# A change to a kernel

A Trainium2 kernel in raw Bass. Each change is traced through the code before it is run; then its result is given, and at the end why.

## The inputs

From the reference program:

~~~python
D_MODEL = 1024
BATCH = 1
SEQ = 256
DEPTH = 2
CTX_LEN = 256
GRID_W = 64
N_BRANCH = 4
BRANCH_W = D_MODEL // 2
RET_HEADS = 4
RET_DH = BRANCH_W // RET_HEADS
RET_CHUNK = 128
SC_KERNEL = 3
CF_KERNEL = 31
ATT_HEADS = 8
ATT_KV_HEADS = 2
ATT_DH = BRANCH_W // ATT_HEADS
ATT_KV_W = ATT_KV_HEADS * ATT_DH
ATT_BLOCK = 128
WINDOW = 128
ROPE_BASE = 10000.0
ROPE_AXIS_FREQS = ATT_DH // 4
EPS = 1e-6
NEG_INF = -1e30
IN_NAMES = ('ret_q', 'ret_k', 'ret_v', 'ret_z',
            'sc_b', 'sc_c', 'sc_x', 'sc_z',
            'cf_glu', 'cf_z',
            'att_q', 'att_k', 'att_v', 'att_z',
            'merge_gates')
IN_SIZES = (BRANCH_W, BRANCH_W, BRANCH_W, BRANCH_W,
            BRANCH_W, BRANCH_W, BRANCH_W, BRANCH_W,
            2 * BRANCH_W, BRANCH_W,
            BRANCH_W, ATT_KV_W, ATT_KV_W, BRANCH_W,
            N_BRANCH * D_MODEL)
IN_TOTAL = sum(IN_SIZES)
N_MIXERS = 2
N_A = (DEPTH + 1) // 2
N_B = DEPTH // 2
D_RNN = D_MODEL
RG_BLOCKS = 4
def setup_inputs(seed=0):
    out = dict(first_inputs(seed))
    for name, value in second_inputs(seed + 1).items():
        if name != "x":
            out[name + "_2"] = value
    return out
def setup_inputs(seed=0):
    import zlib
    import numpy as np
    out = dict(_drawn_inputs(seed))
    spreads = {}
    factors = {'cf_conv_b': 6.894,
     'cf_ln_b': 8.0,
     'att_sink': 8.0,
     'ffn_conv_b_2': 7.082,
     'rg_conv_b_2': 4.303,
     'rg_ba_2': 48.635,
     'rg_bx_2': 22.341,
     'gla_b_alpha_2': 8.0}
    for name, (base, spread) in spreads.items():
        noise = np.random.default_rng([zlib.crc32(name.encode()), seed]).standard_normal(out[name].shape)
        drawn = base * np.exp(spread * noise) if base else spread * noise
        out[name] = jnp.asarray(drawn.astype(out[name].dtype))
    for name, factor in factors.items():
        out[name] = (out[name] * factor).astype(out[name].dtype)
    return out
~~~

## The kernel

This version passes the check below. Parts that the changes do not touch are left out, as marked.

~~~python
from contextlib import ExitStack
import numpy as np
import concourse.bass as bass
from concourse import mybir
F32 = mybir.dt.float32
F32R = mybir.dt.float32r
ACT = mybir.ActivationFunctionType
ALU = mybir.AluOpType
AX_X = mybir.AxisListType.X
P = 128
D = 1024
KT = D // P
S = 256
ST = S // P
BW = 512
BT = BW // P
HEADS = 4
# ... lines 18 to 20 left out
SC_K, CF_K, FF_K, RG_K = 3, 31, 3, 4
# ... lines 22 to 33 left out
PLAIN = 2
# ... lines 35 to 40 left out
OFF = 48
# ... lines 42 to 45 left out
IN_COL = dict(ret_q=0, ret_k=512, ret_v=1024, ret_z=1536, sc_b=2048, sc_c=2560, sc_x=3072, sc_z=3584,
              cf_a=4096, cf_g=4608, cf_z=5120, att_q=5632, att_kv=6144, att_z=6400, gates=6912)
BRANCHES = dict(ret=0, sc=1, cf=2, att=3)
MERGE_ORDER = ("sc", "ret", "att", "cf")
PARAMS = dict(norm_w=2 * 8, gn_w=2 * 4, sc_w=2 * 4 * SC_K, cf_w=2 * 4 * CF_K, cf_b=2 * 4, ln_w=2 * 4, ln_b=2 * 4,
              sink=2 * 8, b_mod=2 * 24, fin_w=8, decay=16, lam=8, c_vec=24,
              ada_b=2 * 48, norm_g=2 * 4 * 8, ff_w=2 * FF_K * 44, ff_b=2 * 44,
              rg_w=RG_K * 8, rg_b=8, rg_ba=8, rg_bx=8, gla_b=4, gla_g=2, gla_z=8 * 16)
TABLES = dict(ident=P, ones=P, k_pos=4, eps=1, eps2=1, turn=P, band=2 * P, cos=S, sin=S, ahead=2 * S, behind=2 * S, q_pos=2 * S)
# ... lines 55 to 57 left out
FIRST_SLABS = (("sc_c", 0), ("sc_x", 0), ("sc_c", 256))
# ... lines 59 to 62 left out
def offsets(sizes):
    at, out = 0, {}
    for name, n in sizes.items():
        out[name] = (at, n)
        at += n
    return out, at
PARAM_AT, N_PARAM = offsets(PARAMS)
TABLE_AT, N_TABLE = offsets(TABLES)
class Steps:
    def __init__(self, sem, known):
        self.sem, self.known, self.n, self.now = sem, known, 0, {}
    def does(self, *names):
        self.n += 1
        for name in names:
            assert name not in self.now, name
            self.now[name] = self.n
        return self.sem, 1
    def did(self, name):
        if name in self.now:
            return self.sem, self.now[name]
        return self.sem, (self.known[name] if self.known is not None else 1)
def program(nc, io, counts):
    ctx = ExitStack()
    with ctx:
        def sbuf(name, cols, dtype=F32):
# ... lines 88 to 97 stand in the diff
                    return e.did("emptied " + name)
            return vector.sem, 1
        def used(slab):
            for e in (vector, tensor):
                if "used " + slab in (e.known or {}):
                    return e.did("used " + slab)
            return vector.sem, 1
        slab_landed = [sem(f"slab_landed{i}") for i in range(RING)]
        mod_landed = [sem(f"mod_landed{i}") for i in range(MOD_SLOTS)]
        params_landed, early_landed, tables_landed = sem("params_landed"), sem("early_landed"), sem("tables_landed")
        start_landed = [sem(f"start_landed{i}") for i in range(2 * PAIRS)]
        c_rows_landed, shapes_landed = sem("c_rows_landed"), sem("shapes_landed")
        x_landed, late_landed, out_landed = [sem(f"x_landed{i}") for i in range(2)], sem("late_landed"), sem("out_landed")
        fin_landed = sem("fin_landed")
        ring = [sbuf(f"ring{i}", SLAB) for i in range(RING)]
        params, tables = sbuf("params", N_PARAM), sbuf("tables", N_TABLE)
        xT = sbuf("xT", KT * 2 * S)[:].rearrange("p (t s) -> p t s", t=KT)
        h_parts = [sbuf(n, KT * (2 * S + 16), F32R)[:].rearrange("p (t s) -> p t s", t=KT) for n in ("h_hi", "h_lo")]
        h_flat = [h.rearrange("p t s -> p (t s)") for h in h_parts]
        def tiles_of(h, cols):
            return h[:, OFF:OFF + KT * cols].rearrange("p (t s) -> p t s", t=KT)
        h_hi, h_lo = (tiles_of(h, 2 * S) for h in h_flat)
        g_hi, g_lo = (tiles_of(h, S + 64)[:, :, 0:LATE_N] for h in h_flat)
        x_hi, x_lo = (tiles_of(h, S) for h in h_flat)
        y_hi, y_lo = (h[:, KT * (S + 16):KT * (2 * S + 16)].rearrange("p (t s) -> p t s", t=KT) for h in h_flat)
# ... lines 123 to 129 left out
        def param(name, *dims):
            at, n = PARAM_AT[name]
            ap = params[:, at:at + n]
# ... lines 133 to 139 left out
        def table(name):
            at, n = TABLE_AT[name]
            return tables[:, at:at + n]
        ident, ones, turn = table("ident"), table("ones"), table("turn")
        ones_pp = ones
        eps = table("eps")
        shapes_at = TABLE_AT["cos"][0]
        shapes = tables[:, shapes_at:shapes_at + 2 * D]
        c_rows = shapes.rearrange("p (v n) -> p v n", v=2)
        at = TABLE_AT["ahead"][0]
        level = tables[:, at:at + LATE]
        gla_a = tables[0:16, at + LATE:at + LATE + 512]
# ... lines 152 to 155 left out
        def carve(at, *dims):
            n = int(np.prod(dims))
            assert at + n <= arena_cols, (at, dims)
            ap = arena[:, at:at + n]
# ... lines 160 to 168 left out
        k_wt = [carve(1024 * i, ST, HEADS, P) for i in range(2)]
# ... lines 170 to 174 left out
        att_q = carve(12544, BT, 2 * S)
        z_sil = dict(ret=carve(8448, BT, 2 * S), att=carve(10496, BT, 2 * S), cf=carve(12544, BT, 2 * S))
        merged = carve(8448, KT, 2 * S)
        att_k, att_ks = carve(14592, 2 * S), carve(15104, 2 * S)
        att_v = carve(15616, 2 * ST, P)
        state = carve(16128, HEADS, 2, P)
        branch = dict(ret=ret_o, sc=s_br, cf=f_br, att=att_o)
        def merged_part(l, lo, k):
            if l:
                at = (0, 6400)[k // 4] + OFF + 2 * S * (k % 4) + S * lo
                return arena_r[:, at:at + S]
            if k < 6:
                at = (0, 2304, 6400)[k // 2] + 4 * S * (k % 2) + 2 * S * lo
                return arena_r[:, at:at + 2 * S]
            return (both_lo if lo else both_hi)[:, k, :]
        def parts_of(at):
            return arena_r[:, at:at + BT * 2 * S].rearrange("p (t s) -> p t s", t=BT)
# ... lines 192 to 197 left out
        branch_lo = dict(ret=parts_of(6400), sc=parts_of(2304), cf=parts_of(4352), att=parts_of(0))
        def branch_part(l, lo, b, t):
            if l:
                at = 16704 + OFF + 2 * S * t + S * lo
                return arena_r[:, at:at + S]
# ... lines 203 to 245 left out
        expo_at = stat2, stat
# ... lines 247 to 255 left out
        log_g = small[:, 224:240].rearrange("p (l d h) -> p l d h", l=2, d=2)
# ... lines 257 to 332 left out
        def unit_parts(u):
            n, half, _, _, rows = w_units[u]
# ... lines 335 to 338 left out
        def section(l, name, i, run):
            tiles = (f"att_k {l}", f"att_v {l}") if name == "att_kv" else [f"{name} {l}.{2 * i + j}" for j in range(2)]
            split_cols(f"w {name} {l}.{i}", tiles, io["w_in"][l], IN_COL[name] + 256 * i, run)
        def split_until(tile):
            i = unit_of[tile]
            u = i
            for v in range(i + 1, min(i + AHEAD + 1, len(w_units))):
                if w_units[v][2] != "rg late" or w_units[i][2] == "rg late":
                    u = v
            return u
# ... lines 349 to 372 left out
        for l in range(2):
# ... lines 374 to 380 left out
            for a in ("ret_q", "ret_k", "ret_v", "att_q"):
# ... lines 382 to 443 left out
        def side_tiles(l):
# ... lines 445 to 447 left out
            first, mid = (2, (1, 3)) if l == 0 else (2 * BT, (1,))
            rest = names[first + len(mid):]
# ... lines 450 to 453 left out
            return names[:first], dict(zip(mid, names[first:])), in_step
        def start_slot(p):
            return carve(4 * P * KT * p, KT, 4 * P)
        slab_of = {name: n for n, (name, _, _) in enumerate(stream)}
# ... lines 458 to 462 left out
        block = ctx.enter_context(nc.Block())
        @block.tensor
        def _(pe):
            state_ = dict(bank=0, layer=0)
# ... lines 467 to 479 left out
            def keep_clock(n):
# ... lines 481 to 483 left out
                for _ in range(n):
# ... lines 485 to 588 left out
            def start_group(first, second, third, ready):
# ... lines 590 to 597 left out
                def two_units(k):
                    ready(k)
                    products(first, k)
# ... lines 601 to 629 left out
            for l in range(2):
# ... lines 631 to 677 left out
                for n in range(BT):
                    project(f"att_q {l}.{n}", nx)
                    if n == 0:
                        turn_tokens(f"ret_v {l}.{BT - 1}", act_t[(BT - 1) % 2], 2 * ST)
                project(f"att_k {l}", 2 * S)
                project(f"att_v {l}", 2 * S)
                first, in_ret, in_step = side_tiles(l)
                for name in first:
                    project(name, nx)
                    if name == first[0]:
                        turn_tokens(f"att_v {l}", act_t[0], 2 * ST)
                for t in range(ST):
                    out = open_bank(f"kT {l}.{t}")
                    for hd in range(HEADS):
# ... lines 692 to 694 left out
                for t in range(BT + 1):
                    src = att_q[:, t, 0:S] if t < BT else att_k[:, 0:S]
                    pe.wait_ge(*scalar.did(f"att_q {l}.{t}" if t < BT else f"att_k {l}"))
                    out = open_bank(f"turn {l}.{t}")
                    pe.matmul(out[:, 0:S], turn, src, start=True, stop=True)\
                        .then_inc(*tensor.does(f"filled turn {l}.{t}"))
                units = [(hd, g) for hd in range(HEADS) for g in groups]
# ... lines 702 to 728 left out
                for hd in range(HEADS):
# ... lines 730 to 745 left out
                def att_scores(i):
                    g, t, q = att[i]
                    keys = 0 if g == 0 else S
                    for s in range(2):
                        name = f"as {l}.{i}.{s}"
                        rows = slice(64 * s, 64 * s + 64)
                        k_src = att_k if s == t // 2 else att_ks
                        out = open_bank(name)
                        pe.matmul(out[:, 0:2 * S - keys], att_q[rows, t, S * g + P * q:S * g + P * q + P],
                                  k_src[rows, keys:2 * S], start=True, stop=True)\
                            .then_inc(*tensor.does("filled " + name))
                def att_turn(i):
                    g, t, q = att[i]
                    for s in range(2):
                        name = f"at {l}.{i}.{s}"
# ... lines 761 to 791 left out
                pe.wait_ge(*vector.did(f"att_q roped {l}.{BT - 1}"))
# ... lines 793 to 810 left out
                def heads_turned():
                    for hd in range(HEADS):
# ... lines 813 to 823 left out
                for b in MERGE_ORDER:
                    ahead = bool(l) and b == MERGE_ORDER[0]
                    for n in range(EARLY_GATES, KT if ahead else 0):
# ... lines 827 to 830 left out
                    for i in range(4):
                        for j in range(0 if ahead else 2):
# ... lines 833 to 899 left out
            def rows_out(tag, c, groups, part, ready=None, between=None):
                outs = [open_bank(f"rows {tag}.{c}.{t}") for t in range(ST)]
                first, last = groups[0][0][1][0], groups[-1][-1][1][-1]
                for group in groups:
                    for t in range(ST):
                        for name, ks in group:
                            if t == 0:
                                unit(name)
                            for i, k in enumerate(ks):
                                if ready and t == 0:
                                    ready(k)
                                m = row_products(outs[t][:, 0:2 * S], name, i, part, t, k, k == first, k == last)
# ... lines 912 to 918 left out
            def row_units(name, slabs):
                tiles = [k for at, n in slabs for k in range(at, at + n)]
# ... lines 921 to 1070 left out
        @block.sync
        def _(sp):
            sp.dma_start(params[:], io["params"]).then_inc(params_landed, 16)
            sp.dma_start(tables[:, 0:EARLY], io["tables"][:, 0:EARLY]).then_inc(early_landed, 16)
            def start_slabs(p):
                for h in range(2):
                    at = 2 * P * KT * (2 * p + h)
                    sp.dma_start(arena[:, at:at + 2 * P * KT], io["w_start"][2 * p + h]).then_inc(start_landed[2 * p + h], 16)
# ... lines 1079 to 1083 left out
            def mod_blocks(l, pair, half):
                free = tensor.did(f"filled mod cols {PAIRS - 1}") if l == IN_STAGE else vector.did(f"branch {l}.cf.{BT - 1}")
# ... lines 1086 to 1097 left out
            for n, (name, src, _) in enumerate(stream):
                if name == "w rgo 0":
                    sp.wait_ge(*vector.did(f"expo 1.{HEADS - 1}"))
                    sp.wait_ge(*scalar.did(f"q_dec 1.{HEADS - 1}"))
# ... lines 1102 to 1111 left out
                if n == 4:
                    sp.dma_start(shapes, io["tables"][:, shapes_at:]).then_inc(shapes_landed, 16)
                if name == "w cf_z 0.0":
                    sp.wait_ge(*vector.did(f"expo 0.{HEADS - 1}"))
                    sp.wait_ge(*scalar.did(f"q_dec 0.{HEADS - 1}"))
                    sp.dma_start(shapes, io["c_rows"][:, 0:2 * D]).then_inc(c_rows_landed, 16)
                if name == "w sc_c 1.0":
                    sp.wait_ge(*vector.did("mod 1.23"))
                    sp.dma_start(shapes, io["tables"][:, shapes_at:]).then_inc(shapes_landed, 16)
# ... lines 1121 to 1130 left out
                due += [(n, IN_STAGE, i, None) for i, at in enumerate(IN_AT) if at == n]
# ... lines 1132 to 1141 left out
        @block.scalar
        def _(act):
            def evacuate(name, dst, func=ACT.Copy, also=(), last=True, **kw):
# ... lines 1145 to 1151 left out
            fed = dict(n=0)
            def split_to(last):
                while fed["n"] <= last:
                    u = fed["n"]
                    act.wait_ge(*landed(w_units[u][0]))
                    if u >= PARTS:
                        act.wait_ge(*tensor.did(f"used unit {u - PARTS}"))
                    src, hi, _ = unit_parts(u)
                    nc.scalar.activation(hi, src, ACT.Copy)\
                        .then_inc(*scalar.does(f"hi {u}"))
                    fed["n"] += 1
            def first_units(tile):
                split_to(unit_of[tile] + PARTS - 1)
            def late_parts(name, src, ready, gain, hi, k):
                act.wait_ge(*ready)
                nc.scalar.activation(hi[:, k, 2:LATE_N], src, ACT.Identity, scale=gain).then_inc(*scalar.does(f"hi {name}.{k}"))
            def shift_high(name, hi, shift):
                nc.scalar.activation(hi[:, :, 0:2], shift.unsqueeze(2).broadcast_to([P, KT, 2]), ACT.Copy)\
# ... lines 1170 to 1180 left out
            def projected(name, dst, func=ACT.Copy, also=(), **kw):
                split_to(split_until(name))
# ... lines 1183 to 1193 left out
            warmed = dict(n=0)
# ... lines 1195 to 1198 left out
            def deviation(name, n, count):
                evacuate(name, stat[:, 0:n], ACT.Sqrt, [f"dev {name}"], scale=1.0 / count, bias=eps)
# ... lines 1201 to 1226 left out
            at = PARAM_AT["decay"][0]
            nc.scalar.activation(lp[0], params[:, at:at + 24], ACT.Abs).then_inc(*scalar.does("lp abs"))
            act.wait_ge(*scalar.did("lp abs"))
            nc.scalar.activation(lp[1], lp[0], ACT.Exp, scale=-1.0).then_inc(*scalar.does("lp exp"))
# ... lines 1231 to 1236 left out
            for l in range(2):
# ... lines 1238 to 1249 left out
                if l:
                    act.wait_ge(shapes_landed, 32)
                def first_out(kind, n, late):
                    name = f"{kind} {l}.{n}"
                    freed, to, func, late_func = ("cx", 0, ACT.Copy, ACT.Identity) if kind == "sc_c" \
                        else ("u", 2, ACT.Sigmoid, ACT.Sigmoid)
                    if l == 0:
                        split_to(split_until(name))
# ... lines 1258 to 1271 left out
                else:
# ... lines 1273 to 1276 left out
                    for i, name in enumerate(first_tiles(1)):
                        kind, n = name.split(" ")[0], int(name.split(".")[1])
                        if i >= LATE_IN:
                            split_to(split_until(name))
# ... lines 1281 to 1286 left out
                    split_to(split_until("ret_q 1.0"))
# ... lines 1288 to 1290 left out
                for n in range(BT):
                    projected(f"ret_k {l}.{n}", ret_k[:, n, :], also=[f"ret_k {l}.{n}"], scale=K_SCALE)
# ... lines 1293 to 1296 left out
                    projected(f"ret_v {l}.{n}", act_t[n % 2][:], also=[f"rows ret_v {l}.{n}"])
                    if n:
                        turned_v(n - 1)
                for n in range(BT):
                    projected(f"att_q {l}.{n}", att_q[:, n, 0:nx], also=[f"att_q {l}.{n}"])
                    if n == 0:
                        turned_v(BT - 1)
                projected(f"att_k {l}", att_k, also=[f"att_k {l}"])
                projected(f"att_v {l}", act_t[0][:], also=[f"rows att_v {l}"])
                split_to(split_until(f"sc_b {l}.0"))
                evacuate(f"turned att_v {l}", att_v, also=[f"att_v {l}"])
                first, in_ret, in_step = side_tiles(l)
                def decay(hd):
                    act.wait_ge(*vector.did(f"expo {l}.{hd}"))
                    nc.scalar.activation(act_t[2 + hd % 2][:], expo_at[hd % 2][:], ACT.Exp)\
                        .then_inc(*scalar.does(f"decay {l}.{hd}"))
                def side_out(name):
                    split_to(split_until(name))
                    if name.startswith("gate"):
                        n = int(name.split(".")[-1])
                        evacuate(name, early_gate(n), also=[f"gate raw {l}.{n}"])
                        return
                    a, n = name.split("_z ")[0], int(name.split(".")[1])
                    if a in z_sil:
                        evacuate(name, z_part(l, a, n), also=[f"{a}_z raw {l}.{n}"])
                for name in first:
# ... lines 1323 to 1332 stand in the diff
                for hd in range(HEADS):
                    evacuate(f"state {l}.{hd}", state[:, hd, :, :], also=[f"state {l}.{hd}"])
                units = [(hd, g) for hd in range(HEADS) for g in groups]
                def ret_evacuate(hd, g):
                    evacuate(f"ro {l}.{hd}.{g}", ret_o[:, hd, S * g:S * g + S], also=[f"ret_o {l}.{hd}.{g}"])
                for n, (hd, g) in enumerate(units):
                    if n in in_ret:
                        side_out(in_ret[n])
                    if g == 0:
                        if hd >= 2:
                            act.wait_ge(*vector.did(f"q_wt {l}.{hd - 2}"))
                        for d in range(2):
                            a = nc.scalar.activation(act_t[hd % 2][:, S * d:S * d + S],
                                                     table("q_pos")[:, S * d:S * d + S], ACT.Exp,
                                                     scale=log_g[:, l, d, hd:hd + 1])
                        a.then_inc(*scalar.does(f"q_dec {l}.{hd}"))
                        if hd >= 2:
                            decay(hd)
                    if n:
                        ret_evacuate(*units[n - 1])
                ret_evacuate(*units[-1])
                att = [(g, t, q) for g in groups for t in range(BT) for q in range(ST)]
                def att_turned(i):
                    nb = 4 - 2 * att[i][0]
                    for s in range(2):
                        if i >= 1:
                            act.wait_ge(*tensor.did(f"filled ao {l}.{i - 1}"))
                        evacuate(f"at {l}.{i}.{s}", act_t[2 + s][:, 0:P * nb], also=[f"att_t {l}.{i}.{s}"])
                for i in range(len(att) + 1):
                    if i < len(att):
# ... lines 1363 to 1366 left out
                        for s in range(2):
# ... lines 1368 to 1370 left out
                            nc.scalar.activation(exps[o + s][:, 0:n], bank(name)[:, 0:n], ACT.Exp, scale=ATT_SCALE,
# ... lines 1372 to 1383 left out
                def high_parts(b):
                    for t in range(BT):
                        act.wait_ge(*vector.did(f"branch {l}.{b}.{t}"))
                        nc.scalar.activation(branch_part(l, 0, b, t), branch[b][:, t, 0:nx], ACT.Copy)\
# ... lines 1388 to 1391 left out
                split_to(split_until(f"gate {l}.{MERGE_ORDER[0]}.{EARLY_GATES - 1}" if l else f"att_z {l}.{BT - 1}"))
# ... lines 1393 to 1397 left out
                for hd in range(HEADS):
# ... lines 1399 to 1401 left out
                gates("cf", range(2))
                act.wait_ge(*vector.did(f"gq {l}.{HEADS - 1}"))
                nc.scalar.activation(head_stats[2], head_stats[1], ACT.Sqrt, scale=1.0 / P, bias=eps)\
                    .then_inc(*scalar.does(f"dev gv {l}"))
                def heads_stored():
                    for hd in range(HEADS):
                        evacuate(f"gt {l}.{hd}", ret_o[:, hd, 0:nx], ACT.Identity, [f"gn {l}.{hd}"],
                                 scale=param("gn_w", 2)[:, l, hd:hd + 1])
# ... lines 1410 to 1414 left out
                gates("cf", range(2, BT))
# ... lines 1416 to 1424 left out
                def conformer_silus():
                    for n in range(BT):
                        act.wait_ge(*vector.did(f"ln {l}.{n}"))
                        nc.scalar.activation(f_br[:, n, 0:nx], f_br[:, n, 0:nx], ACT.Silu,
                                             scale=param("ln_w", 2)[:, l, n:n + 1], bias=param("ln_b", 2)[:, l, n:n + 1])\
# ... lines 1430 to 1438 left out
                def merged_high(k):
                    act.wait_ge(*vector.did(f"merged {l}.{MERGE_ORDER[-1]}.{k}"))
                    nc.scalar.activation(merged_part(l, 0, k), merged_tile(l, k), ACT.Copy)\
                        .then_inc(*scalar.does(f"hi merged {l}.{k}"))
                m = 0
                if l:
# ... lines 1445 to 1447 left out
                    for n in range(EARLY_GATES, KT):
                        split_to(split_until(f"gate {l}.{MERGE_ORDER[0]}.{n}"))
                        evacuate(f"gate {l}.{MERGE_ORDER[0]}.{n}", gate_at(l, n), ACT.Sigmoid, [f"gate {l}.{n}"])
                    for n in range(KT):
                        split_to(split_until(f"br {l}.{MERGE_ORDER[0]}.{n}"))
# ... lines 1453 to 1457 left out
                for b in MERGE_ORDER[1 if l else 0:]:
# ... lines 1459 to 1461 left out
                    for n in range(KT):
                        split_to(split_until(f"gate {l}.{b}.{n}"))
# ... lines 1464 to 1469 left out
                        if n % 2 and (b != MERGE_ORDER[-1] or n < KT - 1):
                            split_to(split_until(f"br {l}.{b}.{n}"))
# ... lines 1472 to 1483 left out
                for n in range(KT + 1):
                    if n < KT:
                        split_to(split_until(f"out {l}.{n}"))
                    if n:
# ... lines 1488 to 1492 left out
                        else:
                            late_parts("x2", xT[:, k, 0:S], vector.did(f"x out 1.{k}"), fin_gain[:, k:k + 1], g_hi, k)
                            square_tile("n2 0", S, k, xT[:, k, 0:S], vector.did(f"x out 1.{k}"),
                                        lambda i: vector.did(f"added n2 0.{max(i, 1)}"), scale=fin_root[:, k:k + 1])
                if l == 0:
                    split_to(split_until("sc_c 1.0"))
                    deviation("n1 1", 2 * S, D)
                else:
                    split_to(split_until("rgx 0"))
                    evacuate("n2 0", stat[:, 0:S], ACT.Sqrt, ["dev n2 0"], scale=1.0 / D, bias=table("eps2"))
# ... lines 1503 to 1514 left out
            def root(dst, src, bias, ready, name):
                for r in ready:
                    act.wait_ge(*r)
                nc.scalar.activation(dst, src, ACT.Sqrt, scale=1.0 / D, bias=bias).then_inc(*scalar.does(name))
# ... lines 1519 to 1525 left out
            def gain_diag(tag, n):
                l, q = gain_of[tag]
                nc.scalar.activation(row_diag[:, P * n:P * n + P], ident, ACT.Identity,
                                     scale=gain2[l][:, q, n:n + 1])\
# ... lines 1530 to 1532 left out
            def boundary(tag, name, first, gain, factors, shift):
# ... lines 1534 to 1536 left out
                split_to(unit_of[first])
                x_sum(tag, 0)
                split_to(unit_of[first] + 1)
                split_to(unit_of[first] + 2)
# ... lines 1541 to 1546 left out
                def with_gain(k):
                    act.wait_ge(*tensor.did(f"filled {name} turned {k // 2}"))
                    nc.scalar.activation(pair_tile(k), bank(f"{name} turned {k // 2}")[:, S * (k % 2):S * (k % 2) + S],
                                         ACT.Identity, scale=factors[:, k:k + 1])\
# ... lines 1551 to 1560 left out
            def high_tile(tag, src, ready, n):
                act.wait_ge(*vector.did(f"{ready} {n}"))
                nc.scalar.activation(y_hi[:, n, :], src[:, n, :], ACT.Copy).then_inc(*scalar.does(f"hi {tag}.{n}"))
            def ffn(l):
                fw, fb = param("ff_w", 2, FF_K), param("ff_b", 2)
                m = 0
                for i in range(11):
                    for nm in ("ffg", "ffv"):
                        for j in range(2):
# ... lines 1570 to 1572 left out
                            split_to(split_until(name))
                            if m >= 4:
                                act.wait_ge(*vector.did(f"ff_free {l}.{m - 4}"))
                            evacuate(name, act_t[m % 4][:, 0:S], ACT.Identity, [f"tap {name}"], last=False,
                                     scale=fw[:, l, FF_K - 1, c:c + 1], bias=fb[:, l, c:c + 1])
# ... lines 1578 to 1590 left out
                    if l == 0 and i == KT:
                        act.wait_ge(*vector.did("x fin.1.1"))
                        nc.scalar.activation(z_hi, param("gla_z", KT), ACT.Copy).then_inc(*scalar.does("z hi"))
# ... lines 1594 to 1611 left out
            def ff_high(l, n):
                act.wait_ge(*vector.did(f"ff_act {l}.{n}"))
                nc.scalar.activation(ff_part(0, n), ff_act[:, n, :], ACT.Copy).then_inc(*scalar.does(f"hi ff {l}.{n}"))
            rw, rb = param("rg_w", RG_K), param("rg_b")
            act.wait_ge(*vector.did("xb z"))
            for n in range(KT):
# ... lines 1618 to 1620 left out
                nc.scalar.activation(xc[:, n, :], xb_pad[:, n, 0:S], ACT.Identity, scale=rw[:, 0, n:n + 1],
# ... lines 1622 to 1631 left out
            for h in range(2):
                act.wait_ge(*vector.did(f"rate {h}"))
                nc.scalar.activation(four(rr, h), four(tt_, h), ACT.Exp, scale=-1.0).then_inc(*scalar.does(f"a {h}"))
# ... lines 1635 to 1642 left out
            def x_turned(i):
                t, h = i // 2, i % 2
                evacuate(f"x turned {i}", x_half(t, h), ACT.Copy, [f"x raw {i}"], last=False)
# ... lines 1646 to 1669 left out
            split_to(split_until("glaq 0"))
            evacuate("gla z", zT[0:16, :], also=["zT"])
            def q_out(n):
                evacuate(f"glaq {n}", gq[:, n, :], also=[f"gq {n}"], scale=GLA_DK ** -0.5)
# ... lines 1674 to 1680 left out
            for hd in range(GLA_H):
                act.wait_ge(*scalar.did(f"le {hd}"))
                nc.scalar.activation(le[:, hd, :], le[:, hd, :], ACT.Exp, scale=-1.0)\
# ... lines 1684 to 1699 left out
            def level_exp(n):
                j = (7 + n) % 8
                act.wait_ge(*vector.did(f"ldiff {j}"))
                nc.scalar.activation(lv[:, j, :], lv[:, j, :], ACT.Exp, scale=1.0 / 16.0)\
# ... lines 1704 to 1717 left out
            def turned_high(n):
                act.wait_ge(*tensor.did(f"filled gla turned {n}"))
                nc.scalar.activation(y_hi[:, n, :], bank(f"gla turned {n}")[:, 0:S], ACT.Identity,
                                     scale=param("gla_g")[:, n % 2:n % 2 + 1]).then_inc(*scalar.does(f"hi gla.{n}"))
# ... lines 1722 to 1731 left out
                    r_out(0, 1)
            split_to(unit_of["glar 1.3"])
            for hd in range(GLA_H):
                for t in range(ST):
                    i = ST * hd + t
                    act.wait_ge(*tensor.did(f"filled go {hd}"))
                    if i:
                        act.wait_ge(*scalar.did(f"head sum {i - 1}"))
                    nc.scalar.activation(act_t[t][:, 0:S], bank(f"go {hd}")[:, 256 * t:256 * t + 256], ACT.Square,
                                         accum_out=head_sums[:, i:i + 1]).then_inc(*scalar.does(f"head sum {i}"))
            act.wait_ge(*scalar.did("head sum 7"))
            nc.scalar.activation(head_dev, head_sums, ACT.Sqrt, scale=1.0 / (2 * P), bias=eps).then_inc(*scalar.does("head dev"))
            r_out(1, 0)
            for n in range(4):
                turned_high(n)
            split_to(unit_of["y gla.0.1"])
            r_out(1, 1)
            split_to(unit_of["y gla.0.3"])
            for n in range(4, KT):
                turned_high(n)
            warm_sqrt("gla")
            split_to(unit_of["y gla.1.1"])
            for t in range(ST):
                row_sum("gla", 0, t)
# ... lines 1756 to 1761 stand in the diff
                ins.then_inc(*vector.does(*names))
            def after(name):
                dve.wait_ge(*vector.did(name))
            def filled(name):
                dve.wait_ge(*tensor.did("filled " + name))
            def settled():
                dve.wait_ge(vector.sem, vector.n)
            def inverse(name, n):
                settled()
                dve.wait_ge(*scalar.did(f"dev {name}"))
                step(nc.vector.reciprocal(stat2[:, 0:n], stat[:, 0:n]), f"rinv {name}")
                after(f"rinv {name}")
            def normed(name, groups, factors, gain, shift, hi=h_hi, lo=h_lo):
                def tile(k):
                    if k >= 4:
                        after(f"lo {name}.{k - 4}")
                    for g in groups:
                        sl = slice(S * g, S * g + S)
                        ins = nc.vector.scalar_tensor_tensor(dve_t[k % 4][:, sl], xT[:, k, sl], gain(k, g),
                                                             factors[:, sl], ALU.mult, ALU.mult)
                        step(ins, *([f"normed {name}.{k}"] if g == groups[-1] else []))
                def low(i):
                    dve.wait_ge(*scalar.did(f"hi {name}.{i}"))
                    after(f"normed {name}.{i}")
# ... lines 1786 to 1806 left out
            fed = dict(n=0)
            def split_to(last):
                while fed["n"] <= last:
                    u = fed["n"]
                    dve.wait_ge(*scalar.did(f"hi {u}"))
                    if u >= PARTS:
                        dve.wait_ge(*tensor.did(f"used unit {u - PARTS}"))
                    src, hi, lo = unit_parts(u)
                    step(nc.vector.tensor_tensor(lo, src, hi.bitcast(F32), ALU.subtract),
                         f"lo {u}", *(["used " + stream[w_units[u][0]][0]] if w_units[u][3] else []))
                    fed["n"] += 1
# ... lines 1818 to 1820 left out
            def split_for(tile):
                split_to(split_until(tile))
# ... lines 1823 to 1848 left out
            def start_modulation(p):
# ... lines 1850 to 1852 left out
                for q in range(2):
                    c = KT * q + 2 * p
                    step(nc.vector.tensor_tensor(mod1[0][:, c:c + 2, :], out[:, q], bcast(param("b_mod", 2)[:, 0, c:c + 2], 2),
                                                 ALU.add), *([f"start scale {p}", "emptied " + name] if q else [f"start shift {p}"]))
                after(f"start scale {p}")
# ... lines 1858 to 1872 left out
            def decays():
                at = PARAM_AT["decay"][0]
                both = params[:, at:at + 24]
# ... lines 1876 to 1896 left out
                step(nc.vector.tensor_scalar(small[:, 224:240], soft_p[:, 0:16], -1.0, None, ALU.mult), "log_g")
# ... lines 1898 to 1900 left out
                after("log_g")
                for l in range(2):
                    for d in range(2):
                        for t in range(ST):
                            ins = nc.vector.tensor_scalar(k_decay[:, l, d, t, :], log_g[:, l, d, :],
                                                          table("k_pos")[:, 2 * d + t:2 * d + t + 1], None, ALU.mult)
                            step(ins, *(["k_exps"] if (l, d, t) == (1, 1, 1) else []))
            for l in range(2):
# ... lines 1909 to 1935 left out
                if l:
                    dve.wait_ge(shapes_landed, 32)
# ... lines 1938 to 1985 left out
                if l == 0:
# ... lines 1987 to 1992 left out
                    dve.wait_ge(shapes_landed, 16)
# ... lines 1994 to 2047 left out
                        normed_low("n1 1 ctx", 1, k)
                settled()
                cw, cb = param("cf_w", 2, CF_K), param("cf_b", 2)
                after(f"u z1 {l}")
                for k in range(CF_K):
                    for n in range(BT):
                        if (BT * k + n) % 6 == (0 if l else 5):
                            split_to(min(fed["n"], unit_of[f"sc_z {l}.0"]))
                        src, dst = u_pad[l][:, n, 0:ng, k:k + S], grouped(f_br[:, n, 0:nx])
                        name = f"cf {l}.{n}.{k}" if k < CF_K - 1 else f"conv {l}.{n}"
                        if k == 0:
                            after(f"u {l}.{n}")
                            step(nc.vector.tensor_scalar(dst, src, cw[:, l, k, n:n + 1], cb[:, l, n:n + 1],
                                                         ALU.mult, ALU.add), name)
                        else:
                            after(f"cf {l}.{n}.{k - 1}")
                            step(nc.vector.scalar_tensor_tensor(dst, src, cw[:, l, k, n:n + 1], dst, ALU.mult, ALU.add),
                                 name)
                settled()
                first, in_ret, in_step = side_tiles(l)
                def side_in(name):
                    if name.startswith("sc_b"):
                        n = int(name.split(".")[1])
                        filled(name)
                        step(nc.vector.tensor_tensor(s_br[:, n, 0:nx], bank(name)[:, 0:nx], s_br[:, n, 0:nx], ALU.mult),
# ... lines 2073 to 2091 stand in the diff
                dve.wait_ge(*scalar.did("k_decay"))
                for t in range(ST):
                    name = f"kT {l}.{t}"
                    filled(name)
                    for d in range(2):
# ... lines 2097 to 2102 stand in the diff
                    name = f"turn {l}.{t}"
                    filled(name)
                    if t >= 2:
# ... lines 2106 to 2113 stand in the diff
                step(nc.vector.tensor_copy(att_ks[0:64, :], att_k[64:P, :]))
                step(nc.vector.tensor_copy(att_ks[64:P, :], att_k[0:64, :]), f"att_ks {l}")
                units = [(hd, g) for hd in range(HEADS) for g in groups]
                for n, (hd, g) in enumerate(units):
                    if g == 0:
                        if hd >= 2:
                            expo(hd)
                        dve.wait_ge(*scalar.did(f"q_dec {l}.{hd}"))
                        if hd >= 2:
                            dve.wait_ge(*tensor.did(f"filled ro {l}.{hd - 2}.0"))
                        dve.wait_ge(*scalar.did(f"ret_q {l}.{hd}"))
                        for d in range(2):
                            ins = nc.vector.tensor_tensor(dve_t[hd % 2][:, S * d:S * d + S], ret_q[:, hd, 0:S],
                                                          act_t[hd % 2][:, S * d:S * d + S], ALU.mult)
                            step(ins, *([f"q_wt {l}.{hd}"] if d else []))
                        dve.wait_ge(*scalar.did(f"decay {l}.{hd}"))
                    name = f"rs {l}.{hd}.{g}"
                    filled(name)
                    if n >= 2:
                        dve.wait_ge(*tensor.did("filled ro %d.%d.%d" % (l, *units[n - 2])))
                    step(nc.vector.tensor_tensor(dve_t[2 + n % 2][:], bank(name)[:], act_t[2 + hd % 2][:], ALU.mult),
                         f"ret_p {l}.{hd}.{g}", "emptied " + name)
                    if n in in_ret:
                        split_for(in_ret[n])
                    if n - 1 in in_ret:
# ... lines 2139 to 2141 left out
                def att_max(i):
                    g, t, q = att[i]
                    o = 2 * (i % 2)
                    for s in range(2):
                        name = f"as {l}.{i}.{s}"
                        filled(name)
                        if g == 0:
                            c = P * (1 - q)
                            step(nc.vector.tensor_tensor(bank(name)[:, c:c + P], bank(name)[:, c:c + P],
                                                         table("band")[:, P * q:P * q + P], ALU.add), f"band {l}.{i}.{s}")
# ... lines 2152 to 2164 left out
                def att_weights(i):
# ... lines 2166 to 2176 left out
                    for s in range(2):
                        if i >= 2:
                            dve.wait_ge(*tensor.did(f"filled at {l}.{i - 2}.{s}"))
# ... lines 2180 to 2210 left out
                for hd in range(HEADS):
                    dve.wait_ge(*scalar.did(f"ret_o {l}.{hd}.{groups[-1]}"))
                    step(nc.vector.tensor_reduce(of_head(0, hd), by_tile(ret_o[:, hd, 0:nx]), AX_X, ALU.add), f"gm {l}.{hd}")
                for hd in range(HEADS):
# ... lines 2215 to 2230 left out
                for hd in range(HEADS):
# ... lines 2232 to 2237 left out
                for hd in range(HEADS):
# ... lines 2239 to 2246 left out
                def later_branch(a):
                    for n in range(BT):
                        if a == "ret":
                            dve.wait_ge(*scalar.did(f"gn {l}.{n}"))
                        if a == "cf":
                            dve.wait_ge(*scalar.did(f"ln {l}.{n}"))
                        gate_branch(a, n)
                if l == 0:
# ... lines 2255 to 2257 left out
                    later_branch("cf")
# ... lines 2259 to 2264 left out
                for b in MERGE_ORDER:
                    ahead = bool(l) and b == MERGE_ORDER[0]
                    for n in range(KT):
# ... lines 2268 to 2272 left out
                        else:
                            if n % 2 == 0 and not ahead:
# ... lines 2275 to 2277 left out
                            if n % 2 == 0 and not ahead:
# ... lines 2279 to 2297 left out
                        if ahead and n in (3, 4, 5):
# ... lines 2299 to 2346 left out
            def row_stored(tag, c, t):
# ... lines 2348 to 2350 left out
                at, n = (c, 1) if tag == "rg" and c < PLAIN else (2 * c - 2 if tag == "rg" else 2 * c, 2)
                step(nc.vector.tensor_tensor(y_rows(t)[:, at:at + n, :],
                                             bank(f"rows {tag}.{c}.{t}")[:, 0:S * n].rearrange("p (a s) -> p a s", a=n),
                                             gain_row(tag)[:, at:at + n, :], ALU.mult),
# ... lines 2355 to 2385 left out
            def boundary(tag, name, l, q, first):
# ... lines 2387 to 2392 left out
                split_to(unit_of[first] + 1)
# ... lines 2394 to 2413 left out
                split_to(unit_of[first] + 2)
# ... lines 2415 to 2642 left out
                dve.wait_ge(*scalar.did("r_sil 1.1"))
                after(f"scaled head {hd}")
                step(nc.vector.tensor_tensor(gla_o[:, 1, v], gla_o[:, 1, v], r_sil[:, 1, v], ALU.mult), f"gla_y {hd}.1")
            for hd in range(2):
                for t in range(ST):
                    head_scaled(hd, t)
            for hd in (2, 3):
                scaled_early(hd)
            for n in range(2):
                turned_low(n)
            for hd in (2, 3):
                head_scaled(hd, 0)
            for n in range(2, 4):
                turned_low(n)
            split_to(unit_of["y gla.0.1"])
            for hd in (2, 3):
                gated_late(hd)
            split_to(unit_of["y gla.0.3"])
            for n in range(4, KT):
                turned_low(n)
            split_to(unit_of["y gla.1.1"])
            for t in range(ST):
                row_stored("gla", 0, t)
                row_totalled("gla", t)
# ... lines 2667 to 2673 stand in the diff
    p, i = np.arange(P), np.arange(S)
    out = {"ident": np.eye(P), "ones": np.ones((P, P)), "eps": np.full((P, 1), EPS), "eps2": np.full((P, 1), EPS * EPS)}
    turn = np.zeros((P, P))
    half = ATT_DH // 2
    for m in range(P):
        r = m % ATT_DH
        turn[m + half if r < half else m - half, m] = -1.0 if r < half else 1.0
    out["turn"] = turn
    freqs = ATT_DH // 4
    inv = (np.float32(10000.0) ** (-np.arange(freqs, dtype=np.float32) / np.float32(freqs))).astype(np.float32)
    row, col = (i // 64).astype(np.float32), (i % 64).astype(np.float32)
    angle = np.concatenate([inv[:, None] * row[None], inv[:, None] * col[None]], 0).astype(np.float32)
    angle = np.tile(angle, (P // half, 1))
    out["cos"], out["sin"] = np.cos(angle), np.sin(angle)
    j = p[:, None, None] + P * np.arange(ST)[None, :, None]
    dist = i[None, None, :] - j
    out["behind"] = np.maximum(dist, 0).reshape(P, -1)
    out["ahead"] = np.maximum(-dist, 0).reshape(P, -1)
    out["q_pos"] = np.tile(np.concatenate([i + 1, S - i])[None], (P, 1))
    pos = p[:, None] + P * np.arange(ST)[None]
    out["k_pos"] = np.concatenate([S - 1 - pos, pos], 1)
    q, k = p[:, None], p[None, :]
    out["band"] = np.concatenate([np.where(k <= q, 0.0, -1e30), np.where(k >= q, 0.0, -1e30)], 1)
    masks = []
# ... lines 2698 to 2703 left out
def pack_params(a):
# ... lines 2705 to 2712 left out
    parts = dict(norm_w=cols(a["norm_w"]), gn_w=cols(a["ret_gn_w"]), sc_w=cols(a["sc_conv_w"]), cf_w=cols(a["cf_conv_w"]),
                 cf_b=cols(a["cf_conv_b"]), ln_w=cols(a["cf_ln_w"]), ln_b=cols(a["cf_ln_b"]), sink=rows(a["att_sink"]),
                 b_mod=cols(a["b_mod"]), fin_w=cols(a["final_norm_w"]), decay=rows(a["ret_decay"]),
# ... lines 2716 to 2722 left out
def kernel(**inputs):
# ... lines 2724 to 2731 left out
    first = [w_in[:, :, IN_COL[name] + c:IN_COL[name] + c + 2 * P].transpose(1, 0, 2) for name, c in FIRST_SLABS]
    arrays["w_first"] = np.ascontiguousarray(np.stack(first).reshape(len(FIRST_SLABS), P, -1))
# ... lines 2734 to 2740 left out
    def build(counts):
# ... lines 2742 to 2744 left out
        return nc, program(nc, io, counts)
    _, counts = build(None)
    nc, again = build(counts)
    assert again == counts
    r = _run(nc, [{f"in_{n}": a for n, a in arrays.items()}], core_ids=[0])
    return np.ascontiguousarray(np.asarray(r.results[0]["out"]))[None]
~~~

## The check

Each version is built for the chip and then run in the instruction-level simulator with its race detector on. The run must end, and the outputs must be finite and agree with the reference within bounds. A version can fail by a data race, a semaphore race, a deadlock, NaN or inf, wrong values, a read of memory that it has not written, or a refusal by the build. The simulator fills memory that was never written with NaN and refuses most reads of bytes that still belong to an earlier tile.

## Change 1, to the kernel above

~~~diff
--- before.py
+++ after.py
@@ -88,10 +88,11 @@
             return ctx.enter_context(nc.sbuf_tensor(name, [P, cols], dtype))
         def sem(name):
             return ctx.enter_context(nc.semaphore(name))
-        counts = counts or dict(tensor=None, vector=None, scalar=None)
+        counts = counts or dict(tensor=None, vector=None, scalar=None, gpsimd=None)
         tensor = Steps(sem("tensor_done"), counts["tensor"])
         vector = Steps(sem("vector_done"), counts["vector"])
         scalar = Steps(sem("scalar_done"), counts["scalar"])
+        gpsimd = Steps(sem("gpsimd_done"), counts["gpsimd"])
         def emptied(name):
             for e in (vector, scalar):
                 if "emptied " + name in (e.known or {}):
@@ -1323,10 +1324,6 @@
                     side_out(name)
                 for hd in range(2):
                     decay(hd)
-                for hd in range(2, HEADS):
-                    act.wait_ge(*scalar.did(f"decay {l}.{hd - 2}"))
-                    nc.scalar.activation(expo_at[hd % 2][:], table("ahead"), ACT.Copy, scale=log_g[:, l, 1, hd:hd + 1])\
-                        .then_inc(*scalar.does(f"expo0 {l}.{hd}"))
                 if l == 0:
                     act.wait_ge(*vector.did("k_exps"))
                     nc.scalar.activation(small[:, 80:112], small[:, 80:112], ACT.Exp).then_inc(*scalar.does("k_decay"))
@@ -1756,6 +1753,23 @@
             split_to(unit_of["y gla.1.3"])
             boundary("gla", "n3 1", "ffg 1.0", "ffn 1", gain2[1][:, 2, :], mod2[1][:, 24:24 + KT])
             ffn(1)
+        @block.gpsimd
+        def _(pool):
+            for l in range(2):
+                def expo0(hd):
+                    nc.gpsimd.tensor_scalar(expo_at[hd % 2][:], table("ahead"), log_g[:, l, 1, hd:hd + 1], None, ALU.mult)\
+                        .then_inc(*gpsimd.does(f"expo0 {l}.{hd}"))
+                pool.wait_ge(shapes_landed, 16 + 16 * l)
+                pool.wait_ge(*vector.did(f"cf {l}.0.0"))
+                for hd in range(2):
+                    expo0(hd)
+                for t in range(BT + 1):
+                    q = att_q[:, t, 0:S] if t < BT else att_k[:, 0:S]
+                    pool.wait_ge(*tensor.did(f"filled turn {l}.{t}"))
+                    nc.gpsimd.tensor_tensor(q, q, table("cos"), ALU.mult).then_inc(*gpsimd.does(f"rope1 {l}.{t}"))
+                for hd in range(2, HEADS):
+                    pool.wait_ge(*scalar.did(f"decay {l}.{hd - 2}"))
+                    expo0(hd)
         @block.vector
         def _(dve):
             def step(ins, *names):
@@ -2073,19 +2087,10 @@
                              f"sb {l}.{n}", "emptied " + name)
                 def expo(hd):
                     at = expo_at[hd % 2][:]
-                    if hd < 2:
-                        step(nc.vector.tensor_scalar(at, table("ahead"), log_g[:, l, 1, hd:hd + 1], None, ALU.mult),
-                             f"expo0 {l}.{hd}")
-                        after(f"expo0 {l}.{hd}")
-                    else:
-                        dve.wait_ge(*scalar.did(f"expo0 {l}.{hd}"))
+                    dve.wait_ge(*gpsimd.did(f"expo0 {l}.{hd}"))
                     step(nc.vector.scalar_tensor_tensor(at, table("behind"), log_g[:, l, 0, hd:hd + 1], at,
                                                         ALU.mult, ALU.add), f"expo {l}.{hd}")
                 for name in first:
-                    if name == first[-1]:
-                        split_to(split_until(name) - 1)
-                        for hd in range(2):
-                            expo(hd)
                     split_for(name)
                     side_in(name)
                 settled()
@@ -2097,6 +2102,8 @@
                         step(nc.vector.tensor_tensor(k_wt[d][:, t, :, :], bank(name)[:].rearrange("p (h n) -> p h n", h=HEADS),
                                                      bcast(k_decay[:, l, d, t, :], P), ALU.mult),
                              f"k_wt {l}.{t}.{d}", *(["emptied " + name] if d else []))
+                for hd in range(2):
+                    expo(hd)
                 settled()
                 for t in range(BT + 1):
                     q = att_q[:, t, 0:S] if t < BT else att_k[:, 0:S]
@@ -2106,8 +2113,8 @@
                         after(f"roped {l}.{t - 2}")
                     step(nc.vector.tensor_tensor(dve_t[t % 2][:, 0:S], bank(name)[:, 0:S], table("sin"), ALU.mult),
                          f"rope0 {l}.{t}", "emptied " + name)
-                    step(nc.vector.tensor_tensor(q, q, table("cos"), ALU.mult), f"rope1 {l}.{t}")
-                    after(f"rope1 {l}.{t}")
+                    after(f"rope0 {l}.{t}")
+                    dve.wait_ge(*gpsimd.did(f"rope1 {l}.{t}"))
                     step(nc.vector.tensor_tensor(q, q, dve_t[t % 2][:, 0:S], ALU.add),
                          f"roped {l}.{t}", *([f"att_q roped {l}.{t}"] if t < BT else []))
                 after(f"roped {l}.{BT}")
@@ -2667,7 +2674,7 @@
             split_to(unit_of["y gla.1.3"])
             boundary("gla", "n3 1", 1, 2, "ffg 1.0")
             ffn(1)
-    return dict(tensor=tensor.now, vector=vector.now, scalar=scalar.now)
+    return dict(tensor=tensor.now, vector=vector.now, scalar=scalar.now, gpsimd=gpsimd.now)
 WEIGHTS = ("w_in", "w_branch", "w_out", "ffn_w_up_2", "ffn_w_down_2", "rg_w_in_2", "rg_wa_2",
            "rg_wx_2", "rg_w_out_2", "gla_w_in_2", "gla_w_out_2", "gla_w_alpha_2")
 def shape_tables():
~~~

### Trace

1. The hunks, in order.
- H1: adds the counter `gpsimd` on a new semaphore `gpsimd_done`, and a fourth key in `counts`.
- H2: removes from ScalarE the `expo0 {l}.{hd}` Copy for hd 2, 3 into `expo_at[hd % 2]`, with its wait on scalar `decay {l}.{hd-2}`.
- H3: adds a GpSimd block. Per layer it holds `expo0` for hd 0, 1, five in-place `rope1` products on `att_q[:, t, 0:S]` and `att_k[:, 0:S]`, then `expo0` for hd 2, 3.
- H4: VectorE `expo(hd)` waits on gpsimd `expo0`. The `name == first[-1]` block goes, with `split_to(split_until(name) - 1)` and `expo(0)`, `expo(1)`.
- H5: `expo(0)`, `expo(1)` now follow the `kT`/`k_wt` loop.
- H6: VectorE drops `rope1` and waits on its own `rope0` and on gpsimd `rope1`.
- H7: returns `gpsimd.now`.

2. Counter and legality. GpSimd counts per layer: expo0 0, 1 are 1, 2; rope1 0..4 are 3..7; expo0 2, 3 are 8, 9; layer 1 runs 10..18. Only GpSimd increments `gpsimd_done`, by 1. `tables` and `arena` slices and `log_g` (in `small`) feed `tensor_scalar` and `tensor_tensor`; no `bank(...)` operand appears in the block. The allocation of `stat`, `stat2` is left out. `table("ahead")` is 2·S = 512 columns, as in the removed VectorE line. No refusal shows.

3. GpSimd inputs. `cos`, `sin`, `ahead` lie from `shapes_at` on: 256+256+512+512+512 = 2048 = 2·D, matching `shapes`. The printed increments of `shapes_landed` give 16 at `n == 4` and 32 at `"w sc_c 1.0"`, so `16 + 16 * l` is exact. `log_g` is written on VectorE at step `"log_g"` with `after("log_g")`; the calling line of `decays()` is left out. `cf {l}.0.0` follows `settled()`, so it covers earlier VectorE work.

4. Removed `split_to(split_until(name) - 1)`. `split_for(name)` follows at once and feeds up to `split_until(name)`, one unit further. No unit is lost.

5. Does moving `expo(0)`, `expo(1)` later close a cycle? ScalarE order: `for name in first: side_out(name)`, then `decay(0)`, `decay(1)`, then
`act.wait_ge(*vector.did("k_exps"))` and the Exp named `k_decay` when `l == 0`.
`decay(hd)` begins with `act.wait_ge(*vector.did(f"expo {l}.{hd}"))`.

6. VectorE order after the change: the `first` loop, `settled()`, then `dve.wait_ge(*scalar.did("k_decay"))` (printed just before `for t in range(ST): name = f"kT {l}.{t}"`), the `k_wt` loop, then `expo(0)`. Before the change `expo(0)` and `expo(1)` stood inside the `first` loop, ahead of that wait.

7. Layer 0 by hand. ScalarE reaches `decay(0)` and waits for the vector count of `expo 0.0`. That increment sits on a VectorE instruction behind the wait for scalar `k_decay`. The Exp that raises `k_decay` sits on ScalarE behind the wait in `decay(0)`. The Trainium skill, "PSUM — Partial Sum Buffer", states that the ScalarE and VectorE queues are strict FIFO, so neither instruction can pass the wait ahead of it.

8. Can another increment meet either wait? `scalar_done` is raised only by ScalarE, and the number of `k_decay` is larger than those of `decay 0.0` and `decay 0.1`, since `does` counts in program order. ScalarE stops below both, so the value is never reached. `vector_done` is raised only by VectorE; `expo 0.0` now numbers above `k_wt 0.0.0` .. `k_wt 0.1.1`, none of which start. `k_decay` is named once, because `does` asserts `name not in self.now`. Both builds succeed: the second takes numbers from `known`, and `again == counts` holds. The cycle ScalarE `decay(0)` → VectorE `expo 0.0` → ScalarE `k_decay` is closed on every schedule. In layer 1 `k_decay` would already be met, but layer 1 is never reached.

9. What runs on GpSimd before the stall? `expo0 0.0` writes `stat2` and `expo0 0.1` writes `stat`, after `cf 0.0.0`. Among the earlier users of these in layer 0 are `deviation` (ScalarE writes `stat`) and `inverse` (VectorE waits `dev {name}`, reads `stat`, writes `stat2`). VectorE readers before the `settled()` above `cw, cb = ...` are complete when `cf 0.0.0` increments, and the ScalarE write is covered through `dve.wait_ge(*scalar.did(f"dev {name}"))`. Between `cf 0.0.0` and the old place of `expo`, the printed VectorE lines touch `u_pad`, `f_br`, `s_br` and unit parts. The rest of `side_in` prints nothing on `stat`. ScalarE's printed projections in that window write `ret_k`, `act_t`, `att_q`, `att_k`, `att_v`. The ScalarE lines at the start of the layer are left out. No unordered access shows here.

10. Does `rope1` run before the stall? It waits for `filled turn 0.t`. TensorE runs `kT 0.0`, `kT 0.1`, then `turn 0.0` .. `turn 0.4`, each through `open_bank`, whose lines are left out; some turns may fill before a bank must be emptied. For t = 0, `att_q[:, 0, 0:256]` is written by ScalarE (`att_q 0.0`), the matmul waits on it and increments on completion, and GpSimd rewrites it after that. For t = 4 the operand is `att_k[:, 0:256]`, waited as `att_k 0`. Another TensorE reader of these bytes, `att_scores`, comes after `pe.wait_ge(*vector.did(f"att_q roped {l}.{BT - 1}"))`. The five products touch disjoint bytes, so no GpSimd instruction reads what its neighbour wrote.

11. VectorE rope, past the stall. `after(f"rope0 ...")` orders `dve_t[t % 2]`, and the wait on gpsimd `rope1` orders `q`. The sum q·cos + turned·sin is unchanged.

12. `expo0` for hd 2, 3 waits `decay {l}.{hd-2}`, the reader of the same buffer, which itself waited `expo {l}.{hd-2}`. The removed ScalarE wait is carried over. GpSimd also stops here, at count 7 at most, as `decay 0.0` never completes.

13. DMA overwrite of `shapes` at `"w cf_z 0.0"` waits vector `expo 0.3`, which waits gpsimd count 9. The Trainium skill, "GPSIMD Engine Reference", calls completion a join of all eight cores, each taking its share in order, so count 9 covers the `cos` and `ahead` reads.

14. Weighing. The build shows no refusal, and raw waits are resolved by number without a cycle check in the printed code. The riskiest access before the stall is the early write of `stat2` and `stat`, closed for printed lines by `settled()` ahead of `cf 0.0.0`; a race there is only possible through unprinted lines. The cycle of steps 7 and 8 is certain in layer 0 and ranks first. The run is expected to stop with ScalarE waiting for `expo 0.0` and VectorE waiting for `k_decay`.

Verdict before the run: it deadlocks (chance of passing: 2 in 100).

### Result

The version deadlocked.

~~~text
DeadlockException: Deadlock detected!
simulate(): machine quiescent with 16 timeline(s) still parked — deadlock:
  core 0 I-1222: parked on SemWait { wait: SyncWait { sync_type: semaphore, id: 101, ant_name: Some("vector_done"), wait_mode: sem_ge_imm, wait_value: Some(294), wait_reg: None }, receive_overhead_ns: 12 }
  core 0 I-12271: parked on SemWait { wait: SyncWait { sync_type: semaphore, id: 101, ant_name: Some("vector_done"), wait_mode: sem_ge_imm, wait_value: Some(315), wait_reg: None }, receive_overhead_ns: 0 }
  core 0 I-13165: parked on SemWait { wait: SyncWait { sync_type: semaphore, id: 101, ant_name: Some("vector_done"), wait_mode: sem_ge_imm, wait_value: Some(297), wait_reg: None }, receive_overhead_ns: 8 }
  core 0 I-16408: parked on SemWait { wait: SyncWait { sync_type: semaphore, id: 102, ant_name: Some("scalar_done"), wait_mode: sem_ge_imm, wait_value: Some(101), wait_reg: None }, receive_overhead_ns: 35 }
[cut]
~~~

## Trying a fix

Steps 7 and 8 found this cycle. Likely `vector_done` 297 in I-13165 is `expo 0.0`, awaited by ScalarE, and `scalar_done` 101 in I-16408 is `decay 0.0`, awaited by GpSimd. The message is cut. Issuing `k_decay` before `decay(0)` breaks it and keeps the later `expo`.

~~~diff
--- before.py
+++ after.py
@@ -1323,9 +1323,9 @@
                 for name in first:
                     side_out(name)
-                for hd in range(2):
-                    decay(hd)
                 if l == 0:
                     act.wait_ge(*vector.did("k_exps"))
                     nc.scalar.activation(small[:, 80:112], small[:, 80:112], ACT.Exp).then_inc(*scalar.does("k_decay"))
+                for hd in range(2):
+                    decay(hd)
                 for hd in range(HEADS):
                     evacuate(f"state {l}.{hd}", state[:, hd, :, :], also=[f"state {l}.{hd}"])
~~~

`k_decay` needs only `k_exps`, which VectorE issues ahead of its `k_decay` wait. VectorE can then run `k_wt` and `expo(0)`, releasing `decay(0)`. The counts are recomputed by both builds and no memory is added. The remaining risk is a hidden race: GpSimd writes `stat` and `stat2` early, and the lines that share them are partly left out. The printed waits also order `rope1` and the later `expo0`, so a pass is more likely. Chance of passing: 82 in 100.

The patched version passed the check.

The pass confirms that the reordered ScalarE lines cure the fault; the version was not run on a chip. No part of the change or wait is given up. Moving both `expo` calls ahead of VectorE's `k_decay` wait would likely do too (not run). That `k_exps` comes ahead of that wait was a guess, since the call of `decays()` is left out. So was tying 101 to `decay 0.0`: VectorE's wait for `k_decay` is also on `scalar_done`.

## Why change 1 failed

An increment must not stand behind a wait that can be met only by increments which, directly or through other engines, come after that same increment. The Trainium skill, "PSUM — Partial Sum Buffer", gives the FIFO order of ScalarE and VectorE on which this rests.

ScalarE's two `decay` calls stood ahead of the `k_decay` Exp in the original kernel too. There the block under `if name == first[-1]` ran both `expo` calls ahead of VectorE's wait. The waits cannot be met on any schedule, so a chip would hang too (not run).

The trace in hindsight. The trace's forecast was right. Steps 5 to 8 decided it, and they hold.

Steps 3 (the call of `decays()`), 9 (the start of the ScalarE layer) and 10 (`open_bank`) rested on left-out lines and said so. Step 10's claim about `att_scores` also rests on left-out lines: only its definition is printed, not its call. The wait quoted there, `att_q roped {l}.{BT - 1}`, also does not cover the product on `att_k` at t = 4.

The patched version keeps the GpSimd block unchanged, and its run reports no race in the early writes of `stat2` and `stat`, in `rope1`, or in the overwrite of `shapes`. That settles nothing about the chip.

To carry over. When a producer is moved later in one engine's stream, list the cross-engine waits it now stands behind, and check whether an engine that must meet them waits, directly or through other engines, for that producer first.
